# A change to a kernel

A Trainium2 kernel in raw Bass. Each change is traced through the code before it is run; then its result is given, and at the end why.

## The inputs

From the reference program:

~~~python
D_MODEL = 1024
BATCH = 1
SEQ = 256
DEPTH = 1
DEC_BATCH = 8
DEC_SEQ = 1
PAST_LEN = 2048
PAGE_SIZE = 128
N_HEADS = 16
QK_NOPE = 64
QK_ROPE = 32
QK_DIM = QK_NOPE + QK_ROPE
V_HEAD = 64
Q_LORA = 384
KV_LORA = 256
ROPE_THETA = 10000.0
CONV_CH = 1024
CONV_WIDTH = 31
CONV_BUF = CONV_WIDTH - 1
D_FF = 2816
N_BRANCH = 2
N_MOD = 9
Q_BLOCK = 128
EPS = 1e-6
IN_COLS = Q_LORA + KV_LORA + QK_ROPE + 2 * CONV_CH + N_BRANCH * D_MODEL
kernel_name = 'hybrid_mla_conformer_conv_macaron_step'
~~~

The reference program's inputs, by name, type and shape:

~~~text
x_prompt: float32 [1, 256, 1024]
x_sample: float32 [8, 1, 1024]
c_prompt: float32 [1, 1024]
c_sample: float32 [8, 1024]
cache_kv_latent: float32 [160, 128, 256]
cache_k_rope: float32 [160, 128, 32]
state_conv: float32 [8, 30, 1024]
page_table: int32 [8, 16]
w_ada: float32 [1024, 9216]
b_ada: float32 [9216]
g_norm_ffn1: float32 [1024]
w_ffn1_in: float32 [1024, 5632]
w_ffn1_out: float32 [2816, 1024]
g_norm_mix: float32 [1024]
w_in: float32 [1024, 4768]
g_q_lat: float32 [384]
w_uq: float32 [384, 16, 96]
g_q_head: float32 [96]
g_kv_lat: float32 [256]
w_uk: float32 [256, 16, 64]
w_uv: float32 [256, 16, 64]
g_k_head: float32 [96]
w_attn_out: float32 [16, 64, 1024]
w_dw: float32 [31, 1024]
b_dw: float32 [1024]
g_conv_norm: float32 [1024]
b_conv_norm: float32 [1024]
w_conv_out: float32 [1024, 1024]
w_out: float32 [1024, 1024]
g_norm_ffn2: float32 [1024]
w_ffn2_in: float32 [1024, 5632]
w_ffn2_out: float32 [2816, 1024]
~~~

## The kernel

This version passes the check below. Parts that the changes do not touch are left out, as marked.

~~~python
from contextlib import ExitStack
import numpy as np
import concourse.bass as bass
from concourse import mybir
F32 = mybir.dt.float32
F32R = mybir.dt.float32r
I32 = mybir.dt.int32
ALU = mybir.AluOpType
ACT = mybir.ActivationFunctionType
AX_X = mybir.AxisListType.X
ds = bass.ds
P = 128
# ... lines 13 to 15 left out
NB = 8
T = SEQ + NB
NT = 3
TILES = [(0, 128), (128, 128), (256, NB)]
H = 16
NOPE, ROPE, VH = 64, 32, 64
QK = NOPE + ROPE
QL, KL = 384, 256
LAT = QL + KL + ROPE
# ... lines 25 to 47 left out
def constants():
# ... lines 49 to 53 left out
    half = ROPE // 2
    inv = np.float32(10000.0) ** (-np.arange(half, dtype=np.float32) / np.float32(half))
    for t, pos in enumerate([np.arange(128), np.arange(128, 256), np.full(128, PAST)]):
# ... lines 57 to 63 left out
class Own:
    def __init__(self, eng, sem):
        self.eng, self.sem, self.n, self.i, self.step = eng, sem, 0, None, 0
    def done(self, ins):
        ins.then_inc(self.sem, 1)
        self.n += 1
    def value(self):
        return self.n if self.i is None else self.i * self.step + self.n
    def wait(self):
        self.eng.wait_ge(self.sem, self.value())
    def loop(self, i, step):
        self.i, self.step, self.at = i, step, self.n
# ... lines 76 to 78 left out
def decoder_layer(nc, x, out):
    ctx = ExitStack()
    with ctx:
# ... lines 82 to 84 left out
        def sb(name, shape, dt=F32, at=None):
            size = 4 * int(np.prod(shape[1:]))
            size = (size + 31) // 32 * 32
            if at is None:
                at = base[0]
                base[0] += size
            assert at + size <= 229344, (name, at, size)
            return nc.alloc_sbuf_tensor_at(name, shape, dt, offset=at)
# ... lines 93 to 112 left out
        table = sb("table", [1, PAGES], I32)
        ident = const[:, C_ID:C_ID + P]
        W = base[0]
        wukH = sb("wukH", [P, 2, D], F32R, at=W)
        wukL = sb("wukL", [P, 2, D], F32R, at=W + 8192)
        wukF = sb("wukF", [P, 2, D], at=W + 16384)
        wukT = sb("wukT", [P, H // 2, KL], at=W + 16384)
        wuvF = sb("wuvF", [P, 2, D], at=W + 16384)
        yH = sb("yH", [P, KT, T], F32R, at=W)
        yL = sb("yL", [P, KT, T], F32R, at=W + 8448)
        Z = W + 24576
        zbuf = sb("zbuf", [P, KT, CW - 1 + T], at=Z)
        stbuf = sb("stbuf", [P, KT, NB, CW - 1], at=Z + 9408)
        oH = sb("oH", [P, KT, T], F32R, at=Z)
        oL = sb("oL", [P, KT, T], F32R, at=Z + 8448)
        X = Z + 17088
        o = X
        crow = sb("crow", [NS, D], at=o); o += 4096
        vrow = sb("vrow", [P, P], at=o); o += 512
        dwrow = sb("dwrow", [CW, D], at=o); o += 4096
        xrow = sb("xrow", [P, 2, D], at=o); o += 8192
        xsrow = sb("xsrow", [NB, D], at=o); o += 4096
        strow = sb("strow", [120, 2, D], at=o); o += 8192
        grow = sb("grow", [1, B_N], at=o); o += 3328
        arow = sb("arow", [P, 2, 256], at=o); o += 2048
        o = X
        aH = sb("aH", [P, FT, T], F32R, at=o); o += FT * T * 4
        aL = sb("aL", [P, FT, T], F32R, at=o); o += FT * T * 4
        sg = sb("sg", [P, 2, T], at=o); o += 2112
        a32 = sb("a32", [P, 2, T], at=o); o += 2112
        o = X
        lat = sb("lat", [P, NT, LAT], at=o)
# ... lines 145 to 151 stand in the diff
        krT = sb("krT", [P, 2, P], at=o + 12544)
        nsum = sb("nsum", [P, 2, NPG, H], at=o + 13568)
        krq = sb("krq", [P, NPG, ROPE], at=o + 15616)
        ssr = sb("ssr", [P, 2, NPG], at=o + 17664)
        o += 18624
# ... lines 157 to 162 stand in the diff
        fin = sb("fin", [P, NT, D], at=o)
        o += 32768
        qtok = sb("qtok", [P, NT, H, QK], at=o)
        sS = sb("sS", [P, 2, 384], at=o + 8192)
        pS = sb("pS", [P, 2, 384], at=o + 11264)
        pTs = sb("pTs", [P, 2, 384], at=o + 14336)
        zst = sb("zst", [CW - 1 + NB, D], at=o)
        ctmp = sb("ctmp", [P, 2, T], at=o)
        sqb = sb("sqb", [P, 2, D], at=o)
        kTH = sb("kTH", [P, 2, KL], F32R, at=o + 8192)
        kTL = sb("kTL", [P, 2, KL], F32R, at=o + 10240)
        S = sb("S", [P, 2, NPG + 1, H], at=o + 12288)
        Pr = sb("Pr", [P, 2, NPG + 1, H], at=o + 14464)
        qabs = sb("qabs", [P, NB, 2, H], at=o + 17408)
        o += 18432
        vtok = sb("vtok", [P, 2, D], at=o)
        olrow = sb("olrow", [H, NB, KL], at=o)
        o += 8192
        qaH = sb("qaH", [P, NB, 2, H], F32R, at=o); o += 1024
        qaL = sb("qaL", [P, NB, 2, H], F32R, at=o); o += 1024
        qbd = sb("qbd", [P, NB, 4, H], at=o); o += 2048
        snew = sb("snew", [NB, NB, H], at=o); o += 512
        kvn = sb("kvn", [NB, KL], at=o); o += 1024
        kvTn = sb("kvTn", [P, 2, NB], at=o); o += 64
        krTn = sb("krTn", [ROPE, NB], at=o); o += 32
        qnT = sb("qnT", [P, H // 2, NB], at=o); o += 256
        qrT = sb("qrT", [P, H, NB], at=o); o += 512
        olat = sb("olat", [P, 2, H, NB], at=o); o += 1024
        krope = sb("krope", [P, NT, ROPE], at=o); o += 384
        ss6 = sb("ss6", [P, 6], at=o); o += 32
        ri6 = sb("ri6", [P, 6], at=o); o += 32
        hss = sb("hss", [P, 6, H], at=o); o += 384
        hrs = sb("hrs", [P, 6, H], at=o); o += 384
        gqk = sb("gqk", [P, 1], at=o); o += 32
        gqkb = sb("gqkb", [NB, QK], at=o); o += 384
        nm = sb("nm", [P, 2, 2], at=o); o += 32
        ls = sb("ls", [P, 2, 2], at=o); o += 32
        rl = sb("rl", [P, 2, 2], at=o); o += 32
        mx = sb("mx", [P, 2, H], at=o); o += 128
        gmx = sb("gmx", [P, 2, H], at=o); o += 128
        lsum = sb("lsum", [P, 2, H], at=o); o += 128
# ... lines 204 to 210 stand in the diff
        memz = sem("memz")
        vec_ps, gain_ps, x_ps, st_ps = map(sem, ["vec_ps", "gain_ps", "x_ps", "st_ps"])
        vec_sb, gain_sb, x_sb, st_sb = map(sem, ["vec_sb", "gain_sb", "x_sb", "st_sb"])
        wukh_done, wukl_done = sem("wukh_done"), sem("wukl_done")
        arow_done, at_ps = sem("arow_done"), sem("at_ps")
        cs_pad, cs_hi, cs_lo, qah_done = sem("cs_pad"), sem("cs_hi"), sem("cs_lo"), sem("qah_done")
        kT_ps, kTH_done, kTL_done, kn_ps, knsq_done, knsum_done = map(
            sem, ["kT_ps", "kTH_done", "kTL_done", "kn_ps", "knsq_done", "knsum_done"])
        norm_sum, norm_root = sem("norm_sum"), sem("norm_root")
        w_in = [sem(f"w_in{k}") for k in range(4)]
        w_hi, w_lo, w_used = sem("w_hi"), sem("w_lo"), sem("w_used")
        g_free = sem("g_free")
        sq_done, ssq_ps, root_done, un_done, uh_done, u_ready = map(
            sem, ["sq_done", "ssq_ps", "root_done", "un_done", "uh_done", "u_ready"])
        sg_done, prod_done, ah_done = sem("sg_done"), sem("prod_done"), sem("ah_done")
        lat_sq, lat_root, lat_ready = sem("lat_sq"), sem("lat_root"), sem("lat_ready")
# ... lines 227 to 233 stand in the diff
        def read(eng, n):
            eng.wait_ge(*((use_act, BY_ACT[n]) if n in BY_ACT else (use_dve, BY_DVE[n])))
        latH_done, latL_done, zst_done, z_free = sem("latH_done"), sem("latL_done"), sem("zst_done"), sem("z_free")
        new_sb = sem("new_sb")
        ss6_set, tok_ready, tok_sq, tok_ss, tok_root, tok_done = map(
            sem, ["ss6_set", "tok_ready", "tok_sq", "tok_ss", "tok_root", "tok_done"])
        rest_sb = sem("rest_sb")
        sc_ps, masked, nmax, exp_done, pn_done, pT_ps, pT_sb, pv_ps, o_sb = map(
            sem, ["sc_ps", "masked", "nmax", "exp_done", "pn_done", "pT_ps", "pT_sb", "pv_ps", "o_sb"])
        kv2_in = [sem(f"kv2_in{g}") for g in range(8)]
        sc2_ps, s_sb, mx_done, gmx_done, sub_done, p_done, lsum_done = map(
            sem, ["sc2_ps", "s_sb", "mx_done", "gmx_done",
                  "sub_done", "p_done", "lsum_done"])
        pg_rel, ol_done, os_ps, os_sb = map(sem, ["pg_rel", "ol_done", "os_ps", "os_sb"])
        y_done, mean_ps, yc_done, ysq_done, var_ps, ysd_done, yn_done, ysilu_done, yh_done, yl_done = map(
            sem, ["y_done", "mean_ps", "yc_done", "ysq_done", "var_ps", "ysd_done", "yn_done",
                  "ysilu_done", "yh_done", "yl_done"])
        oh_done, ol2_done = sem("oh_done"), sem("ol2_done")
        mrg_done, mh_done, ml_done = sem("mrg_done"), sem("mh_done"), sem("ml_done")
        fin_ps, fin_sb = sem("fin_ps"), sem("fin_sb")
        own_act, own_dve, own_pool = sem("own_act"), sem("own_dve"), sem("own_pool")
        written = sem("written")
        zst_out = sem("zst_out")
        n_written = [0]
        block = ctx.enter_context(nc.Block())
        def wview(w):
            return w.rearrange("(k p) n -> p k n", p=P)
        @block.sync
        def _(sp):
            def chunk(q, k, src, n_k, width, first=False):
                if not first:
                    sp.wait_ge(w_lo, 4 * q + k - 3)
# ... lines 266 to 270 left out
            sp.wait_ge(memz, 1)
# ... lines 272 to 334 left out
            sp.wait_ge(lat_ready, NT)
            for t, (t0, n) in enumerate(TILES):
# ... lines 337 to 358 left out
            sp.wait_ge(rest_sb, 5)
# ... lines 360 to 369 left out
                        pg = page(NPG * b + p)
                        sp.dma_start(kv2[:, NPG * s + p, :],
                                     x["cache_kv_latent"][ds(pg, 1), :, :].rearrange("o p n -> p (o n)")
                                     ).then_inc(kv2_in[4 * s + g], 16)
                        sp.dma_start(kr2[:, s, p, :],
                                     x["cache_k_rope"][ds(pg, 1), :, :].rearrange("o p n -> p (o n)")
                                     ).then_inc(kv2_in[4 * s + g], 16)
            sample_pages(0, 0, True)
            sample_pages(0, 1, True)
            with sp.Fori(1, 4) as i:
                sample_pages(i, 0, False)
                sample_pages(i, 1, False)
            with sp.Fori(1, 4) as i:
                gate_quad(i)
            pair_stage(Q_AO, wview(x["w_attn_out"].rearrange("h d n -> (h d) n")), 0, 4)
            pair_stage(Q_CO, wview(x["w_conv_out"]), 0, 4)
            pair_stage(Q_WO, wview(x["w_out"]), 0, 4)
            ffn_in(Q_FFN2_IN, x["w_ffn2_in"])
            ffn_out(Q_FFN2_OUT, x["w_ffn2_out"])
            for t, (t0, n) in enumerate(TILES):
                sp.wait_ge(fin_sb, t + 1)
                if t < 2:
                    put(out["y_prompt"][0, t0:t0 + n, :], fin[0:n, t, :])
                else:
                    put(out["y_sample"].rearrange("b o n -> (b o) n"), fin[0:n, t, :])
            sp.wait_ge(written, n_written[0])
            sp.wait_ge(zst_out, 32)
        @block.gpsimd
        def _(pool):
            nc.gpsimd.memset(vrow[:, :], 0.0).then_inc(memz, 1)
            nc.gpsimd.memset(ones[:, :], 1.0).then_inc(memz, 1)
# ... lines 401 to 407 stand in the diff
            for b in range(NB):
                pool.wait_ge(mx_done, b + 1)
                nc.gpsimd.partition_all_reduce(gmx[:, b % 2, :], mx[:, b % 2, :], P, bass.bass_isa.ReduceOp.max
                                               ).then_inc(gmx_done, 1)
        @block.scalar
        def _(act):
            own = Own(act, own_act)
            f = nc.scalar.activation
            def ahead(q, k, width=SLOT):
                act.wait_ge(w_used, 4 * q + k + 1)
                hi(q + 1, k, width)
            def hi(q, k, width):
                act.wait_ge(w_in[k], 16 * q + 16)
                f(wH[:, k, 0:width], raw[:, k, 0:width], ACT.Copy).then_inc(w_hi, 1)
            act.sem_inc(arow_done, 2)
            act.wait_ge(memz, 4)
            act.wait_ge(vec_ps, 1)
            f(csil[:, :, 0:NS], PS[:, 0, 0:KT * NS].rearrange("p (a b) -> p a b", b=NS), ACT.Silu).then_inc(cs_hi, 1)
            f(vecT[:, :], PS[:, 0, 72:72 + V_N], ACT.Copy)
            f(wdw[:, :, :].rearrange("p a b -> p (a b)"), PS[:, 0, 200:200 + KT * CW], ACT.Copy).then_inc(vec_sb, 1)
            act.wait_ge(cs_hi, 1)
            act.wait_ge(cs_pad, 1)
            f(csH[:, :, :], csil[:, :, :], ACT.Copy).then_inc(cs_hi, 1)
            for k in range(4):
                hi(0, k, SLOT)
            with act.Fori(0, 18) as j:
                for m in range(2):
                    for k in range(2):
                        ahead(Q_ADA + j, 2 * m + k)
                    act.wait_ge(at_ps, 2 * j + m + 1)
                    f(arow[0:NS, m, :], PS[0:NS, 4 * m, 0:256], ACT.Copy).then_inc(arow_done, 1)
            act.wait_ge(in_wuk, 16)
            f(wukH[:, :, :], wukF[:, :, :], ACT.Copy).then_inc(wukh_done, 1)
            act.wait_ge(st_ps, 1)
            for i in range(2):
                for j in range(2):
                    f(stbuf[:, 4 * j:4 * j + 4, 4 * i:4 * i + 4, :].rearrange("p f b t -> p f (b t)"),
                      PS[:, 4 + 2 * i + j, 0:480].rearrange("p (f c) -> p f c", f=4), ACT.Copy).then_inc(st_sb, 1)
            def prenorm(n):
# ... lines 447 to 451 left out
                f(uH[:, :, SEQ:T], u[:, :, SEQ:T], ACT.Copy).then_inc(uh_done, 1)
# ... lines 453 to 457 left out
            def gated_group(q, f0, func, halves):
                def go(j, b):
# ... lines 460 to 464 left out
                    if halves:
                        for m in range(2):
                            act.wait_ge(prod_done, f0 + 2 * j + m + 3)
                            f(aH[:, ds(2 * j + m, 1), :].rearrange("p o n -> p (o n)"), a32[:, m, :], ACT.Copy
# ... lines 469 to 490 left out
            for t in (2, 0, 1):
                n = TILES[t][1]
                own.wait()
                f(junk[0:n, 0:QL], PS[0:n, 2 * t, 0:QL], ACT.Square, scale=QL ** -0.5,
                  accum_out=ss6[0:n, 2 * t:2 * t + 1])
                own.done(f(junk[0:n, 512:512 + KL], PS[0:n, 2 * t + 1, 0:KL], ACT.Square, scale=KL ** -0.5,
                           accum_out=ss6[0:n, 2 * t + 1:2 * t + 2]))
            own.wait()
# ... lines 499 to 503 left out
            filled(act, 0)
            for j in range(2):
                f(latH[:, 3 + j, :], PS[:, j, 0:T], ACT.Copy).then_inc(latH_done, 1)
            for j in range(2):
                f(zst[:, 512 * j:512 * j + 512], PS[0:CW - 1 + NB, 2 + j, :], ACT.Copy).then_inc(zst_done, 1)
            filled(act, 1)
            for j in range(3):
                f(latH[:, j, :], PS[:, 4 + j, 0:T], ACT.Copy).then_inc(latH_done, 1)
            for t in range(NT):
                n = TILES[t][1]
                b = 2 * t
                filled(act, 2 + t // 2)
                i_ = f(ktok[t][0:n, :, 0:NOPE], PS[0:n, b:b + 2, :].rearrange("p a (h d) -> p (a h) d", d=NOPE),
                       ACT.Copy)
                i_.then_inc(tok_ready, 1)
            def head_sq(i, tok, n):
                act.wait_ge(tok_sq, i + 1)
                f(junk[0:n, 0:H * QK], tok, ACT.Square).then_inc(tok_ss, 1)
            def head_root(i, n):
                act.wait_ge(tok_root, 2 * i + 1)
                f(hss[0:n, i, :], hss[0:n, i, :], ACT.Sqrt, bias=epsc[0:n, :], scale=1.0 / QK).then_inc(tok_root, 1)
            for t in range(NT):
                n = TILES[t][1]
                head_sq(t, ktok[t][0:n, :, :], n)
                head_root(t, n)
            filled(act, 4)
            f(wukT[:, :, :].rearrange("p a b -> p (a b)"), PS[:, 0:4, :].rearrange("p a b -> p (a b)"),
              ACT.Copy).then_inc(use_act, 1)
            for t in range(2):
                filled(act, 5 + t)
                b = 4 * ((5 + t) % 2)
                f(kT[:, :, 128 * t:128 * t + 128], PS[0:QK, b:b + 4, :].rearrange("p a (h n) -> p (a h) n", n=128),
                  ACT.Copy).then_inc(use_act, 1)
            act.wait_ge(zst_out, 32)
            for n in range(6):
                ahead(Q_UQV + n // 4, n % 4)
                b = 4 * ((7 + n) % 2)
                for t in range(NT):
                    m = TILES[t][1]
                    i_ = f(qtok[0:m, t, :, :].rearrange("p h d -> p (h d)")[:, 256 * n:256 * n + 256],
                           PS[0:m, b + t, 0:256], ACT.Copy)
                i_.then_inc(use_act, 1)
            for n in range(2):
                ahead(Q_UQV + 1, 2 + n)
# ... lines 548 to 571 stand in the diff
                    act.wait_ge(pv_ps, hd - 1)
                f(pTs[:, hd % 2, :], PS[:, 2 + hd % 2, 0:384], ACT.Copy).then_inc(pT_sb, 1)
            for hd in range(H):
                s = hd % 2
                act.wait_ge(nmax, hd + 1)
                if hd >= 2:
                    act.wait_ge(pT_ps, hd - 1)
                    act.wait_ge(pn_done, hd - 1)
                f(pS[:, s, 0:128], sS[:, s, 0:128], ACT.Exp, bias=nm[:, s, 0:1], accum_out=ls[:, s, 0:1])
                f(pS[:, s, 128:384], sS[:, s, 128:384], ACT.Exp, bias=nm[:, s, 1:2], accum_out=ls[:, s, 1:2]
                  ).then_inc(exp_done, 1)
                if hd >= 1:
                    turned(hd - 1)
            turned(H - 1)
            def page_hi(pg, n):
                act.wait_ge(kT_ps, pg + 1)
                act.wait_ge(sc2_ps, pg + 7)
                if n % 4 == 0:
                    f(krT[:, (n // 4) % 2, :], PS[:, 0, KL:KL + P], ACT.Copy)
                f(kTH[:, n % 2, :], PS[:, n % 2, 0:KL], ACT.Copy).then_inc(kTH_done, 1)
            def page_sq(pg, n):
                act.wait_ge(kn_ps, pg + 1)
                act.wait_ge(knsum_done, pg + 1)
                f(sqb[:, n % 2, :], PS[:, 2 + 2 * (n % 2):4 + 2 * (n % 2), :], ACT.Square).then_inc(knsq_done, 1)
            def norm_roots(b, s):
                act.wait_ge(norm_sum, b + 1)
                f(nsum[:, s, :, :], nsum[:, s, :, :], ACT.Sqrt, bias=epsc[:, :], scale=1.0 / QK).then_inc(norm_root, 1)
            def probabilities(b, s):
                act.wait_ge(sub_done, b + 1)
                act.wait_ge(pg_rel, 4 * b + 4)
                f(Pr[:, s, :, :], S[:, s, :, :], ACT.Exp).then_inc(p_done, 1)
            def sequence(b, s, first=False, last=False):
# ... lines 604 to 612 left out
            act.sem_inc(knsq_done, 2)
# ... lines 614 to 622 left out
            f(olat[:, :, :, :], PS[:, 0, 0:256].rearrange("p (k b h) -> p k h b", k=2, b=NB), ACT.Copy
              ).then_inc(os_sb, 1)
            act.wait_ge(os_ps, 1)
            f(oT[:, :, SEQ:T], PS[:, 1, 0:64].rearrange("p (f b) -> p f b", b=NB), ACT.Copy).then_inc(os_sb, 1)
            for kt in range(KT):
# ... lines 628 to 631 left out
                f(oH[:, kt, :], oT[:, kt, :], ACT.Copy).then_inc(oh_done, 1)
# ... lines 633 to 650 left out
            for kt in range(KT):
                act.wait_ge(ysilu_done, kt + 1)
                f(yH[:, kt, :], u[:, kt, :], ACT.Copy).then_inc(yh_done, 1)
# ... lines 654 to 656 left out
            with act.Fori(0, 2) as j:
                for m in range(2):
# ... lines 659 to 661 left out
                    f(uH[:, ds(4 * j + 2 * m, 2), :], mrg[:, ds(4 * j + 2 * m, 2), :], ACT.Copy).then_inc(mh_done, 1)
# ... lines 663 to 669 left out
            for t in range(NT):
                n = TILES[t][1]
                act.wait_ge(fin_ps, t + 1)
                f(fin[0:n, t, :].rearrange("p (a b) -> p a b", a=2), PS[0:n, 2 * t:2 * t + 2, :], ACT.Copy
                  ).then_inc(fin_sb, 1)
        @block.vector
        def _(dve):
# ... lines 677 to 684 left out
            dve.sem_inc(kTL_done, 2)
            dve.sem_inc(knsum_done, 2)
            dve.sem_inc(g_free, 2)
            dve.sem_inc(prod_done, 2)
# ... lines 689 to 711 left out
            for n, (part, g) in enumerate(((CF1, V_G1), (CM, V_GM), (CF2, V_G2))):
# ... lines 713 to 718 left out
            own.wait()
            def prenorm(n):
# ... lines 721 to 723 left out
                own.wait()
# ... lines 725 to 727 left out
                own.wait()
                own.done(v.tensor_tensor(us, us, amod[:, n, :, 1:NS], ALU.mult))
                own.wait()
# ... lines 731 to 764 left out
            def residual(m, b, gate, g):
# ... lines 766 to 773 left out
                own.wait()
# ... lines 775 to 784 left out
            dve.sem_inc(ah_done, 2)
# ... lines 786 to 795 left out
            own.wait()
            def rotate(dst, src, t, n, heads):
                half = ROPE // 2
# ... lines 799 to 804 left out
                own.done(v.tensor_tensor(b_[:, :, 0:half], src[:, :, half:ROPE], bc(sin[:, 0:half]), ALU.mult))
                own.done(v.tensor_tensor(b_[:, :, half:ROPE], src[:, :, 0:half], bc(sin[:, half:ROPE]), ALU.mult))
                own.wait()
                return v.tensor_tensor(dst, a, b_, ALU.add)
            for i, t in enumerate((2, 0, 1)):
# ... lines 810 to 818 left out
                rotate(krope[0:n, t:t + 1, :], PS[0:n, 2 * t + 1, KL:KL + ROPE].unsqueeze(1), t, n, 1
                       ).then_inc(lat_ready, 1)
            dve.wait_ge(lat_ready, NT)
            own.done(v.tensor_copy(kvn[:, :], lat[0:NB, 2, QL:QL + KL]))
            with dve.Fori(0, 2) as i:
                for n in range(2):
# ... lines 825 to 834 left out
                    dve.sem_inc(g_free, 1)
# ... lines 836 to 842 left out
            own.wait()
            dve.sem_inc(use_dve, 1)
# ... lines 845 to 848 left out
            own.done(v.tensor_copy(krTn[:, :], PS[0:ROPE, 7, 0:NB]))
            dve.wait_ge(latL_done, 5)
            own.wait()
            dve.sem_inc(use_dve, 1)
            own.done(v.tensor_tensor(gqk[:, :], vecT[:, V_GQH:V_GQH + 1], vecT[:, V_GKH:V_GKH + 1], ALU.mult))
            own.done(v.tensor_tensor(gqkb[:, :], gbc[0:NB, B_GQH:B_GQH + QK], gbc[0:NB, B_GKH:B_GKH + QK], ALU.mult))
            own.wait()
            own.done(v.tensor_scalar(gqkb[:, :], gqkb[:, :], SCALE, None, ALU.mult))
            v.tensor_scalar(gqk[:, :], gqk[:, :], SCALE, None, ALU.mult).then_inc(rest_sb, 1)
            def head_norm(i, tok3, n, scale_tok=True):
                dve.wait_ge(tok_ss, i + 1)
                v.tensor_reduce(hss[0:n, i, :], junk[0:n, 0:H * QK].rearrange("p (h d) -> p h d", h=H),
                                AX_X, ALU.add).then_inc(tok_root, 1)
                dve.wait_ge(tok_root, 2 * i + 2)
                own.done(v.reciprocal(hrs[0:n, i, :], hss[0:n, i, :]))
                own.wait()
                if scale_tok:
                    return v.tensor_tensor(tok3, tok3, hrs[0:n, i, :].unsqueeze(2).to_broadcast([n, H, QK]), ALU.mult)
            for t in range(NT):
                n = TILES[t][1]
                dve.wait_ge(tok_ready, t + 1)
                own.done(v.tensor_copy(ktok[t][0:n, :, NOPE:QK], krope[0:n, t, :].unsqueeze(1).to_broadcast([n, H, ROPE])))
                own.wait()
                if t >= 1:
                    dve.sem_inc(use_dve, 1)
                dve.sem_inc(tok_sq, 1)
                i_ = head_norm(t, ktok[t][0:n, :, :], n, t < 2)
                if t < 2:
                    i_.then_inc(tok_done, 1)
            for n_ in range(6):
                ahead(Q_UQV + n_ // 4, n_ % 4)
            for n_ in range(2):
# ... lines 881 to 893 stand in the diff
                    own.done(i_)
                    own.wait()
                    own.done(v.tensor_tensor(qtok[0:n, t, :, :], qtok[0:n, t, :, :],
                                             gqkb[:, :].unsqueeze(1).to_broadcast([n, H, QK]), ALU.mult))
                    own.wait()
                    own.done(v.tensor_copy(qnrow[:, :, :], qtok[0:n, t, :, 0:NOPE]))
                    for r in range(4):
# ... lines 901 to 928 stand in the diff
                if hd >= 2:
                    dve.wait_ge(exp_done, hd - 1)
                v.tensor_tensor(sS[:, s, :], PS[:, s, 0:384], const[:, C_MASK:C_MASK + 384], ALU.add
                                ).then_inc(masked, 1)
                dve.wait_ge(masked, hd + 1)
                v.tensor_reduce(nm[:, s, 0:1], sS[:, s, 0:128], AX_X, ALU.max, negate=True)
                v.tensor_reduce(nm[:, s, 1:2], sS[:, s, 128:384], AX_X, ALU.max, negate=True).then_inc(nmax, 1)
            mask_max(0)
            for hd in range(H):
                s = hd % 2
                if hd + 1 < H:
                    mask_max(hd + 1)
                dve.wait_ge(exp_done, hd + 1)
                own.done(v.reciprocal(rl[:, s, :], ls[:, s, :]))
                own.wait()
                v.tensor_scalar(pS[:, s, 0:128], pS[:, s, 0:128], rl[:, s, 0:1], None, ALU.mult)
                v.tensor_scalar(pS[:, s, 128:384], pS[:, s, 128:384], rl[:, s, 1:2], None, ALU.mult
                                ).then_inc(pn_done, 1)
                if hd >= 2 and hd % 2 == 0:
                    dve.wait_ge(pv_ps, hd)
                    v.tensor_copy(oT[:, hd // 2 - 1, 0:SEQ], PS[:, 4 + (hd // 2 - 1) % 2, 0:SEQ]).then_inc(o_sb, 1)
            dve.wait_ge(pv_ps, H)
            v.tensor_copy(oT[:, H // 2 - 1, 0:SEQ], PS[:, 4 + (H // 2 - 1) % 2, 0:SEQ]).then_inc(o_sb, 1)
            def page_lo(pg, n):
                dve.wait_ge(kTH_done, pg + 1)
                v.tensor_tensor(kTL[:, n % 2, :], PS[:, n % 2, 0:KL], kTH[:, n % 2, :].bitcast(F32), ALU.subtract
                                ).then_inc(kTL_done, 1)
            def page_sum(pg, n, s):
                dve.wait_ge(knsq_done, pg + 3)
                v.tensor_reduce(nsum[:, s, n, :], sqb[:, n % 2, :].rearrange("p (h d) -> p h d", h=H),
                                AX_X, ALU.add).then_inc(knsum_done, 1)
            def raw_scores(b, s):
# ... lines 961 to 964 left out
            def rope_squares(b, s):
                kr = kr2[:, s, :, :]
                own.wait()
                own.done(v.tensor_tensor(krq[:, :, :], kr, kr, ALU.mult))
                own.wait()
                own.done(v.tensor_reduce(ssr[:, s, :], krq[:, :, :], AX_X, ALU.add))
            def norm_sums(b, s):
                own.wait()
# ... lines 973 to 976 left out
            def scores(b, s):
                dve.wait_ge(norm_root, b + 1)
                ns = nsum[:, s, :, :]
                own.done(v.reciprocal(ns, ns))
                own.done(v.tensor_copy(S[0:NB, s, NPG, :], snew[:, ds(b, 1), :].rearrange("p o h -> p (o h)")))
                own.wait()
                dve.wait_ge(s_sb, b + 2)
                own.done(v.tensor_tensor(S[:, s, 0:NPG, :], S[:, s, 0:NPG, :], ns, ALU.mult))
                own.wait()
                v.tensor_reduce(mx[:, s, :], S[:, s, :, :].rearrange("p j h -> p h j"), AX_X, ALU.max
                                ).then_inc(mx_done, 1)
# ... lines 988 to 996 left out
            def latent_out(b):
                dve.wait_ge(pg_rel, 4 * b + 12)
                own.wait()
                own.done(v.reciprocal(rden[:, :], PS[0:H, 7, KL:KL + 1]))
                own.wait()
                v.tensor_scalar(olrow[:, ds(b, 1), :].rearrange("p o n -> p (o n)"), PS[0:H, 7, 0:KL], rden[:, :], None,
                                ALU.mult).then_inc(ol_done, 1)
            def tap(f_, t):
# ... lines 1005 to 1007 left out
                own.wait()
# ... lines 1009 to 1012 left out
            def sequence(b, s, first=False, last=False):
                for n in range(NPG):
# ... lines 1015 to 1021 left out
                    if not first:
                        if n == 0:
                            norm_sums(b - 1, 1 - s)
                        if n == 1:
                            scores(b - 1, 1 - s)
# ... lines 1027 to 1036 left out
            dve.sem_inc(s_sb, 1)
            dve.sem_inc(p_done, 2)
            dve.sem_inc(ol_done, 1)
            dve.wait_ge(memz, 6)
# ... lines 1041 to 1050 left out
            scores(7, 1)
# ... lines 1052 to 1058 left out
            own.wait()
            own.done(v.tensor_reduce(ys, dtmp[:, :, :, :], AX_X, ALU.add))
            zn = dtmp[:, 0, :, 0:KT].rearrange("p b f -> p f b")
            own.wait()
            own.done(v.tensor_tensor(zn, zbuf[:, :, CW - 1 + SEQ:CW - 1 + T],
                                     wdw[:, :, CW - 1:CW].to_broadcast([P, KT, NB]), ALU.mult))
            own.wait()
            own.done(v.tensor_tensor(ys, ys, zn, ALU.add))
            own.wait()
# ... lines 1068 to 1070 left out
            dve.sem_inc(z_free, 1)
# ... lines 1072 to 1084 left out
            own.wait()
# ... lines 1086 to 1103 left out
            with dve.Fori(0, 2) as j:
                own.loop(j, 2)
                for m in range(2):
# ... lines 1107 to 1113 left out
                    own.wait()
# ... lines 1115 to 1131 left out
        def _(pe):
# ... lines 1133 to 1138 left out
            def pair(q, ks, kts, banks, mov, nk):
                for i, (dq, k) in enumerate(ks):
                    pe.wait_ge(w_lo, 4 * (q + dq) + k + 1)
                    k0, k1 = kts[i]
                    for m in range(2):
                        for kt in range(k0, k1):
                            c = slice((kt - k0) * 256 + 128 * m, (kt - k0) * 256 + 128 * m + 128)
# ... lines 1146 to 1148 left out
            pe.wait_ge(memz, 4)
# ... lines 1150 to 1156 left out
            pe.sem_inc(at_ps, 2)
            pe.wait_ge(vec_sb, 1)
            pe.wait_ge(cs_lo, 1)
            def mod_rows(j, m):
                pe.wait_ge(arow_done, 2 * j + m + 1)
                for i in range(2):
                    k = 2 * m + i
                    pe.wait_ge(w_lo, 4 * (Q_ADA + j) + k + 1)
                    for kt in range(4):
                        c = slice(256 * kt, 256 * kt + 256)
# ... lines 1167 to 1189 left out
            for kt in range(KT):
                if kt >= 4:
                    pe.wait_ge(x_sb, kt - 3)
                c = slice(P * kt, P * kt + P)
# ... lines 1194 to 1239 left out
            for kt in range(KT):
                q, k = Q_QKV + kt // 4, kt % 4
                pe.wait_ge(w_lo, 4 * q + k + 1)
                for t, (t0, n) in enumerate(TILES):
# ... lines 1244 to 1252 left out
            pe.wait_ge(lat_ready, NT)
# ... lines 1254 to 1257 left out
            for j in range(2):
                for t, (t0, n) in enumerate(TILES):
# ... lines 1260 to 1264 left out
            for j in range(3):
                for t, (t0, n) in enumerate(TILES):
                    tr(PS[:, 4 + j, t0:t0 + n], lat[0:n, t, 128 * j:128 * j + 128], ident[0:n, 0:n])
            tr(PS[0:ROPE, 7, 0:NB], krope[0:NB, 2, :], ident[0:NB, 0:NB]).then_inc(use_ps, 1)
            for t, (t0, n) in enumerate(TILES):
                if t == 0:
                    pe.wait_ge(wukl_done, 1)
                    pe.wait_ge(latL_done, 2)
                    read(pe, 0)
                if t == 2:
                    read(pe, 1)
# ... lines 1276 to 1283 left out
            read(pe, 2)
            for j in range(H // 2):
                for kt in range(2):
                    at = KL * j + 128 * kt
                    i_ = tr(PS[:, at // 512, at % 512:at % 512 + 128], wukF[:, kt, 128 * j:128 * j + 128], ident)
            i_.then_inc(use_ps, 1)
            def by_head(use, tok):
                b = 4 * (use % 2)
                for hd in range(H):
                    i_ = tr(PS[0:QK, b + hd // 4, 128 * (hd % 4):128 * (hd % 4) + 128], tok[:, hd, :], ident)
                i_.then_inc(use_ps, 1)
            for t in range(2):
                read(pe, 3 + t)
                pe.wait_ge(tok_done, t + 1)
                by_head(5 + t, ktok[t])
            pe.wait_ge(latL_done, 5)
            for n_ in range(6):
                q, k = Q_UQV + n_ // 4, n_ % 4
                read(pe, 5 + n_)
                pe.wait_ge(w_lo, 4 * q + k + 1)
                b = 4 * ((7 + n_) % 2)
                for t, (t0, n) in enumerate(TILES):
                    for kt in range(3):
                        i_ = product(PS[0:n, b + t, 0:256], (latH[:, kt, t0:t0 + n], latL[:, kt, t0:t0 + n]),
                                     (wH[:, k, 256 * kt:256 * kt + 256], wL[:, k, 256 * kt:256 * kt + 256]),
                                     kt == 0, kt == 2)
                i_.then_inc(w_used, 1)
            read(pe, 11)
            for n_ in range(2):
                pe.wait_ge(w_lo, 4 * (Q_UQV + 1) + 2 + n_ + 1)
                for t in range(2):
                    for kt in range(2):
                        c = slice(512 * kt, 512 * kt + 512)
                        i_ = product(PS[:, 4 + 2 * n_ + t, :],
# ... lines 1318 to 1336 stand in the diff
                for hd in range(H):
                    a = slice(64 * (hd % 2), 64 * (hd % 2) + 64)
                    at = 64 * kt + NB * (hd // 2)
# ... lines 1340 to 1351 stand in the diff
                    pe.wait_ge(masked, hd - 1)
                mm(PS[:, b, 0:128], qT[:, hd, 0:128], kT[:, hd, 0:128], start=True, stop=True)
                mm(PS[:, b, 128:384], qT[:, hd, 128:256], kT[:, hd, :], start=True, stop=True).then_inc(sc_ps, 1)
            def turn_probs(hd):
                b = 2 + hd % 2
                pe.wait_ge(pn_done, hd + 1)
                if hd >= 2:
                    pe.wait_ge(pT_sb, hd - 1)
                for j in range(3):
                    c = slice(128 * j, 128 * j + 128)
                    i_ = tr(PS[:, b, c], pS[:, hd % 2, c], ident)
                i_.then_inc(pT_ps, 1)
            def values(hd):
                b = 4 + (hd // 2) % 2
                a = slice(64 * (hd % 2), 64 * (hd % 2) + 64)
                vc = slice(VH * hd, VH * hd + VH)
                pe.wait_ge(pT_sb, hd + 1)
                if hd % 2 == 0 and hd >= 4:
                    pe.wait_ge(o_sb, hd // 2 - 1)
                mm(PS[a, b, 0:SEQ], vtok[:, 0, vc], pTs[:, hd % 2, 0:SEQ], start=True, stop=False)
                mm(PS[a, b, 128:SEQ], vtok[:, 1, vc], pTs[:, hd % 2, SEQ:384], start=False, stop=True
                   ).then_inc(pv_ps, 1)
# ... lines 1374 to 1382 stand in the diff
            values(H - 1)
            def turn(use, s, n, pg):
                if n % 4 == 0:
                    pe.wait_ge(kv2_in[4 * s + n // 4], 128 * use + 128)
                pe.wait_ge(kTL_done, pg + 1)
                if n % 4 == 0:
                    tr(PS[:, 0, KL:KL + P], kr2[:, s, n:n + 4, :].rearrange("p a b -> p (a b)"), ident)
                tr(PS[:, n % 2, 0:128], kv2[:, NPG * s + n, 0:128], ident)
                tr(PS[:, n % 2, 128:256], kv2[:, NPG * s + n, 128:256], ident).then_inc(kT_ps, 1)
            def keys(b, n, pg):
                s = n % 2
                pe.wait_ge(kTL_done, pg + 3)
                pe.wait_ge(knsq_done, pg + 1)
                for c in range(2):
                    for kt in range(2):
                        a = slice(128 * kt, 128 * kt + 128)
                        w = slice(512 * c, 512 * c + 512)
                        i_ = product(PS[:, 2 + 2 * s + c, :], (kTH[:, s, a], kTL[:, s, a]),
                                     (wukH[:, kt, w], wukL[:, kt, w]), kt == 0, kt == 1)
                i_.then_inc(kn_ps, 1)
                if n == 0:
                    pe.wait_ge(s_sb, b + 1)
                if n % 4 == 0:
                    mm(PS[:, 6, H * n:H * n + 4 * H], krT[:, (n // 4) % 2, :],
                       qbd[:, ds(b, 1), :, :].rearrange("p o j h -> p (o j h)"), start=True, stop=False)
                for kt in range(2):
                    a = slice(128 * kt, 128 * kt + 128)
                    i_ = product(PS[:, 6, H * n:H * n + H], (kTH[:, s, a], kTL[:, s, a]),
                                 (qaH[:, ds(b, 1), kt, :].rearrange("p o h -> p (o h)"),
                                  qaL[:, ds(b, 1), kt, :].rearrange("p o h -> p (o h)")),
                                 False, kt == 1 and n % 4 == 3)
                i_.then_inc(sc2_ps, 1)
# ... lines 1415 to 1452 left out
            for hd in range(H):
                a = slice(64 * (hd % 2), 64 * (hd % 2) + 64)
# ... lines 1455 to 1480 left out
            for t, (t0, n) in enumerate(TILES):
# ... lines 1482 to 1488 left out
OUTPUTS = [("y_prompt", (1, SEQ, D)), ("y_sample", (NB, 1, D)), ("kv_latent_prompt", (1, SEQ, KL)),
           ("k_rope_prompt", (1, SEQ, ROPE)), ("conv_state_prompt", (1, CW - 1, D)),
           ("kv_latent_sample", (NB, 1, KL)), ("k_rope_sample", (NB, 1, ROPE)),
# ... lines 1492 to 1504 left out
~~~

## The check

Each version is built for the chip and then run in the instruction-level simulator with its race detector on. The run must end, and the outputs must be finite and agree with the reference within bounds. A version can fail by a data race, a semaphore race, a deadlock, NaN or inf, wrong values, a read of memory that it has not written, or a refusal by the build. The simulator fills memory that was never written with NaN and refuses most reads of bytes that still belong to an earlier tile.

## Change 1, to the kernel above

~~~diff
--- before.py
+++ after.py
@@ -145,7 +145,7 @@
         latH = sb("latH", [P, LT, T], F32R, at=o + 8064)
         latL = sb("latL", [P, LT, T], F32R, at=o + 8064 + 5280)
         ropet = sb("ropet", [P, 2, H, ROPE], at=o + 8064)
-        qnrow = sb("qnrow", [NB, H, NOPE], at=o + 8064)
+        qnrow = sb("qnrow", [NB, H, NOPE], at=o + 12160)
         oT = sb("oT", [P, KT, T], at=o)
         mrg = sb("mrg", [P, KT, T], at=o + 8448)
         kr2 = sb("kr2", [P, 2, NPG, ROPE], at=o + 8448)
@@ -157,6 +157,7 @@
         qT = sb("qT", [QK, H, SEQ], at=o)
         kT = sb("kT", [QK, H, SEQ], at=o + 16384)
         ktok = [sb(f"ktok{t}", [P, H, QK], at=a) for t, a in enumerate([o, o + 6144, o + 16384])]
+        qr4 = sb("qr4", [NB, H, 4, ROPE], at=o)
         kv2 = sb("kv2", [P, 2 * NPG, KL], at=o)
         sig = sb("sig", [P, 2 * KT, T], at=o)
         dtmp = sb("dtmp", [P, KT, NB, CW - 1], at=o)
@@ -204,7 +205,6 @@
         rden = sb("rden", [H, 1], at=o); o += 32
         tmp8 = sb("tmp8", [P, 2, NB], at=o); o += 64
         junk = u[:, :, :].rearrange("p a b -> p (a b)")
-        qr4 = junk[0:NB, 0:2048].rearrange("p (h r d) -> p h r d", h=H, r=4)
         PS = ctx.enter_context(nc.psum_tensor("PS", [P, 8, 512], F32))
         in_vec, in_gain, in_wuk, in_x, in_st, in_wuv = map(
             sem, ["in_vec", "in_gain", "in_wuk", "in_x", "in_st", "in_wuv"])
@@ -227,7 +227,7 @@
         use_ps = sem("use_ps")
         use_act, use_dve = sem("use_act"), sem("use_dve")
         FILLED = {n: i + 1 for i, n in enumerate([0, 1, 2, 3, 4, 5, 6, 14, 15, 16, 17, 18])}
-        BY_ACT = {n: i + 1 for i, n in enumerate([4, 5, 6, 7, 8, 9, 10, 11, 12, 13, 14, 15, 17])}
+        BY_ACT = {n: i + 1 for i, n in enumerate([4, 5, 6, 7, 8, 9, 10, 11, 12, 13, 15, 17, 18])}
         BY_DVE = {n: i + 1 for i, n in enumerate([0, 1, 2, 3])}
         def filled(eng, n):
             eng.wait_ge(use_ps, FILLED[n])
@@ -401,7 +401,6 @@
             nc.gpsimd.memset(epsc[:, :], EPS).then_inc(memz, 1)
             nc.gpsimd.memset(arow[:, :, :], 0.0)
             nc.gpsimd.memset(zbuf[:, :, 0:CW - 1], 0.0).then_inc(memz, 1)
-            pool.wait_ge(tok_done, 5)
             nc.gpsimd.memset(qbd[:, :, :, :], 0.0).then_inc(memz, 1)
             pool.wait_ge(pv_ps, H)
             nc.gpsimd.memset(S[:, :, NPG, :], NEG).then_inc(memz, 1)
@@ -548,24 +547,25 @@
             for t in range(2):
                 i_ = f(vtok[:, t, :].rearrange("p (c n) -> p c n", c=2), PS[:, 4 + t:8:2, :], ACT.Copy)
             i_.then_inc(use_act, 1)
-            for t in range(NT):
+            for i, t in enumerate((2, 0, 1)):
                 n = TILES[t][1]
-                head_sq(NT + t, qtok[0:n, t, :, :].rearrange("p h d -> p (h d)"), n)
-                head_root(NT + t, n)
+                if t == 1:
+                    filled(act, 15)
+                    for m in range(2):
+                        i_ = f(qabs[:, :, :, m:H:2],
+                               PS[:, 4 + m, 0:128].rearrange("p (k h b) -> p b k h", k=2, h=H // 2), ACT.Copy)
+                    i_.then_inc(use_act, 1)
+                    act.wait_ge(use_act, BY_ACT[15])
+                    f(qaH[:, :, :, :], qabs[:, :, :, :], ACT.Copy).then_inc(qah_done, 1)
+                head_sq(NT + i, qtok[0:n, t, :, :].rearrange("p h d -> p (h d)"), n)
+                head_root(NT + i, n)
             for t in range(2):
-                filled(act, 14 + t)
+                filled(act, 17 + t)
                 if t == 0:
                     act.wait_ge(rest_sb, 1)
-                b = 4 * ((14 + t) % 2)
+                b = 4 * ((17 + t) % 2)
                 f(qT[:, :, 128 * t:128 * t + 128], PS[0:QK, b:b + 4, :].rearrange("p a (h n) -> p (a h) n", n=128),
                   ACT.Copy, scale=gqk[0:QK, :]).then_inc(use_act, 1)
-            filled(act, 17)
-            for m in range(2):
-                i_ = f(qabs[:, :, :, m:H:2], PS[:, 4 + m, 0:128].rearrange("p (k h b) -> p b k h", k=2, h=H // 2),
-                       ACT.Copy)
-            i_.then_inc(use_act, 1)
-            act.wait_ge(use_act, BY_ACT[17])
-            f(qaH[:, :, :, :], qabs[:, :, :, :], ACT.Copy).then_inc(qah_done, 1)
             def turned(hd):
                 act.wait_ge(pT_ps, hd + 1)
                 if hd >= 2:
@@ -881,13 +881,25 @@
                 ahead(Q_UQV + 1, 2 + n_)
             for n_ in range(7, 14):
                 read(dve, n_)
-            for t in range(NT):
+            def samples_q():
+                filled(dve, 14)
+                own.done(v.tensor_copy(qnT[:, :, :], PS[:, 0, 0:64].rearrange("p (a b) -> p a b", b=NB)))
+                own.done(v.tensor_copy(qrT[:, :, :], PS[:, 0, 64:192].rearrange("p (a b) -> p a b", b=NB)))
+                own.wait()
+                dve.sem_inc(rest_sb, 1)
+                dve.wait_ge(memz, 5)
+                for j in range(4):
+                    a = slice(32 * j, 32 * j + 32)
+                    own.done(v.tensor_copy(qbd[a, :, j, :].rearrange("p b h -> p h b"), qrT[a, :, :]))
+                own.wait()
+                dve.sem_inc(rest_sb, 1)
+            for i, t in enumerate((2, 0, 1)):
                 n = TILES[t][1]
                 part = qtok[0:n, t, :, NOPE:QK]
                 own.done(rotate(part, part, t, n, H))
                 own.wait()
                 dve.sem_inc(tok_sq, 1)
-                i_ = head_norm(NT + t, qtok[0:n, t, :, :], n)
+                i_ = head_norm(NT + i, qtok[0:n, t, :, :], n)
                 if t < 2:
                     i_.then_inc(tok_done, 1)
                 else:
@@ -901,28 +913,19 @@
                         own.done(v.tensor_copy(qr4[:, :, r, :], qtok[0:n, t, :, NOPE:QK]))
                     own.wait()
                     dve.sem_inc(tok_done, 1)
-            filled(dve, 16)
-            own.done(v.tensor_copy(qnT[:, :, :], PS[:, 0, 0:64].rearrange("p (a b) -> p a b", b=NB)))
-            own.done(v.tensor_copy(qrT[:, :, :], PS[:, 0, 64:192].rearrange("p (a b) -> p a b", b=NB)))
-            own.wait()
-            dve.sem_inc(rest_sb, 1)
-            dve.wait_ge(memz, 5)
-            for j in range(4):
-                a = slice(32 * j, 32 * j + 32)
-                own.done(v.tensor_copy(qbd[a, :, j, :].rearrange("p b h -> p h b"), qrT[a, :, :]))
-            own.wait()
-            dve.sem_inc(rest_sb, 1)
+                if t == 0:
+                    samples_q()
             dve.wait_ge(qah_done, 1)
             v.tensor_tensor(qaL[:, :, :, :], qabs[:, :, :, :], qaH[:, :, :, :].bitcast(F32), ALU.subtract
                             ).then_inc(rest_sb, 1)
-            filled(dve, 18)
+            filled(dve, 16)
             own.done(v.tensor_tensor(snew[:, :, :], PS[0:NB, 0, 0:128].rearrange("p (b h) -> p b h", b=NB),
                                      hrs[0:NB, 2, :].unsqueeze(1).to_broadcast([NB, NB, H]), ALU.mult))
             own.wait()
+            dve.sem_inc(rest_sb, 1)
             own.done(v.tensor_tensor(snew[:, :, :], snew[:, :, :],
                                      const[0:NB, C_NEW:C_NEW + 128].rearrange("p (b h) -> p b h", b=NB), ALU.add))
             own.wait()
-            dve.sem_inc(rest_sb, 1)
             def mask_max(hd):
                 s = hd % 2
                 dve.wait_ge(sc_ps, hd + 1)
@@ -1318,19 +1321,15 @@
                                      (latH[:, 3 + kt, 128 * t:128 * t + 128], latL[:, 3 + kt, 128 * t:128 * t + 128]),
                                      (wH[:, 2 + n_, c], wL[:, 2 + n_, c]), kt == 0, kt == 1)
                 i_.then_inc(w_used, 1)
-            for t in range(2):
-                read(pe, 12 + t)
-                pe.wait_ge(tok_done, 3 + t)
-                by_head(14 + t, qtok[:, t, :, :])
-            read(pe, 14)
-            pe.wait_ge(tok_done, 5)
+            read(pe, 12)
+            pe.wait_ge(tok_done, 3)
             for j in range(H // 2):
                 tr(PS[:, 0, NB * j:NB * j + NB], qnrow[:, 2 * j:2 * j + 2, :].rearrange("p a d -> p (a d)"), ident[0:NB, 0:NB])
             for hd in range(H):
                 i_ = tr(PS[:, 0, 64 + NB * hd:64 + NB * hd + NB],
                         qr4[:, hd, :, :].rearrange("p r d -> p (r d)"), ident[0:NB, 0:NB])
             i_.then_inc(use_ps, 1)
-            read(pe, 15)
+            read(pe, 13)
             pe.wait_ge(rest_sb, 2)
             read(pe, 4)
             for kt in range(2):
@@ -1340,12 +1339,17 @@
                     i_ = mm(PS[:, 4 + hd % 2, at:at + NB], wukT[a, hd // 2, 128 * kt:128 * kt + 128], qnT[a, hd // 2, :],
                             start=True, stop=True)
             i_.then_inc(use_ps, 1)
-            read(pe, 17)
+            read(pe, 15)
             for kt in range(2):
                 mm(PS[0:NB, 0, 0:128], kvTn[:, kt, :], qabs[:, :, kt, :], start=(kt == 0), stop=False)
             mm(PS[0:NB, 0, 0:128], krTn[:, :], qrT[0:ROPE, :, :].rearrange("p h b -> p b h"), start=False, stop=True
                ).then_inc(use_ps, 1)
-            pe.wait_ge(rest_sb, 5)
+            for t in range(2):
+                if t == 1:
+                    pe.wait_ge(rest_sb, 5)
+                pe.wait_ge(tok_done, 4 + t)
+                by_head(17 + t, qtok[:, t, :, :])
+            read(pe, 18)
             def scores(hd):
                 b = hd % 2
                 if hd >= 2:
@@ -1374,9 +1378,10 @@
             pe.sem_inc(sc2_ps, 8)
             pe.sem_inc(pg_rel, 8)
             scores(0)
+            scores(1)
             for hd in range(H):
-                if hd + 1 < H:
-                    scores(hd + 1)
+                if hd + 2 < H:
+                    scores(hd + 2)
                 turn_probs(hd)
                 if hd >= 1:
                     values(hd - 1)
~~~

### Trace

1. Hunks in order.
 - `qnrow` moves from o+8064 to o+12160.
 - `qr4` leaves `junk` and becomes an 8192-byte buffer at the base of `qT`.
 - BY_ACT becomes [4..13, 15, 17, 18].
 - Pool loses `wait_ge(tok_done, 5)` before the `qbd` memset.
 - ACT takes q tiles in the order 2, 0, 1, evacuates `qabs` before tile 1, and uses 17/18 for `qT`.
 - DVE gets `samples_q` after t=0; `snew` waits on fill 16, and its fifth `rest_sb` moves between the two `snew` operations.
 - PE reorders uses 14 to 18.
 - The attention loop issues scores two heads ahead.

2. Are the fill counts right? FILLED gives 14→8, 15→9, 16→10, 17→11, 18→12. PE's `use_ps` increments now come in the order: qnrow/qr4 transposes 8, qabs products 9, snew products 10, by_head(17) 11, by_head(18) 12. They match. ACT's `use_act`: wukT 1, kT 2 and 3, six qtok groups 4 to 9, vtok 10, qabs 11, qT 12 and 13. BY_ACT has 13→10, 15→11, 17→12, 18→13. They match.

3. `tok_done`: keys give 1, 2; q tile 2 gives 3 through `dve.sem_inc(tok_done, 1)`; tiles 0 and 1 give 4 and 5. PE waits 3, then `4 + t`. `rest_sb`: gqk 1, two in `samples_q` 2 and 3, qaL 4, snew 5, all from DVE. PE's waits for 2 and 5 name the intended points.

4. Is `qnrow` clear of `ropet`? `ropet` is 2*16*32*4 = 4096 bytes, o+8064 to o+12160; `qnrow` runs o+12160 to o+16256. Rotating tile 0 while PE transposes `qnrow` touches no shared byte. `qnrow` lies over latH and latL (o+8064 to o+18624). Their last readers are the V products of use 13, and DVE passed `read(dve, 13)`, whose ACT copy follows those products. Next tenants: kr2 ends at o+12544 and is loaded after `sp.wait_ge(rest_sb, 5)`, which follows `filled(dve, 14)`; krT, nsum and krq belong to the page phase. Closed.

5. Does `qr4` hit live key data? Its 8192 bytes cover ktok0 and the first 2048 bytes of ktok1. PE reads those in by_head(5) and (6); ACT passed those fills before raising `use_act` to 2 and 3, and DVE has waited for 10 by `read(dve, 13)`. ACT's `qT` write over `qr4` follows `filled(act, 17)`, and the Trainium skill's TensorE page states that matmuls start and complete in program order, so the `qr4` transposes have ended. The name `qr4` has the same four dimensions in all uses.

6. Junk: `qr4` used to sit where tile 0's `head_sq` now writes, which the move cures. Each new `head_sq` waits `tok_sq`, raised only after DVE finished the preceding reduce. Indices NT+i run 3, 4, 5, so `tok_root` waits climb in order. `hrs[0:NB, 2, :]` is still the sample key's root, unaffected by the q order.

7. `qabs` occupies qtok+17408 to 18432, inside tile 2's qtok (12288 to 18432). ACT now writes it before tile 1 is squared. Fill 15 follows PE's `tok_done` 3 wait, hence DVE's copies to `qnrow` and `qr4`; tile 1 ends at 12288. No live byte is lost.

8. Is there a cycle among the engines? DVE finishes tile 2 and raises `tok_done` to 3. Tile 0 runs with ACT's square and root, then `filled(dve, 14)`: PE needs only `read(pe, 12)` and `tok_done` 3. DVE raises `rest_sb` to 2, PE makes qabs, ACT at t=1 passes fill 15, writes qabs and qaH, then squares tile 1, for which DVE has raised `tok_sq` to 6. PE passes `read(pe, 15)` and makes snew. DVE passes `qah_done`, then fill 16, then raises 5, and PE makes by_head(18). No link points back.

9. Banks. Use 14 in bank 0: use 12 occupied 0 to 2, closed by `read(pe, 12)`. Use 15 in banks 4 and 5: V results, `read(pe, 13)`. Use 16 in bank 0: DVE's two copies precede `rest_sb` 2. by_head(17) in 4 to 7: qabs was read, per `read(pe, 15)`. by_head(18) in 0 to 3: DVE's `snew` read is behind `rest_sb` 5, moved to just after that read's `own.wait()`. The second snew operation reads only SBUF, and the printed reader of `snew` is DVE itself. Scores in banks 0 and 1 follow `read(pe, 18)`, which also covers both halves of `qT`.

10. What did Pool's removed wait protect? From X, qbd starts at 18624+32768+18432+8192+2048 = 80064; staging ends at 34560 and the FFN buffers at 50688, so neither reaches it. Nothing printed uses qbd earlier; DVE's writes wait `memz` 5. Increments remain Pool's own, in queue order: zbuf is fourth and qbd fifth. The S memset keeps `pv_ps` H.

11. Scores ahead. scores(0) and scores(1) take separate banks. In trip 0, scores(2) waits `masked` 1, the read of head 0. In trip h, scores(h+2) waits `masked` h+1; mask h needs exp(h-2), which needs turn_probs(h-4) and, through `turned(h-4)`, values(h-6). DVE's own order before mask h also needs pv_ps up to h-2 for even h, values(h-3). PE has issued turn_probs(h-1) and values(h-2) by then. At h=7, mask 7 needs at most values(4), while values(5) is issued. At h=13 scores(15) is last; trips 14 and 15 issue none. sS reuse remains under `exp_done`.

12. The page-load waits around kv2, which overlays qT, are in left-out lines; `rest_sb` 5 still follows the last use of `ropet` and `qnrow`. The wuvF load over wukT is also unseen; qabs products now come earlier in the order.

13. No printed line yields a fault. The riskiest new access is the early reuse of bank 0 by by_head(18) beside DVE's snew read, closed by `pe.wait_ge(rest_sb, 5)` under t == 1; next is `qr4` over ktok, closed by `read(dve, n_)`. The version is expected to pass.

Verdict before the run: it passes the check (chance of passing: 87 in 100).

### Result

The version passed the check.

## Why change 1 passed

A near version deadlocked:

~~~text
DeadlockException: Deadlock detected!
simulate(): machine quiescent with 23 timeline(s) still parked — deadlock:
  core 0 I-2288: parked on SemWait { wait: SyncWait { sync_type: semaphore, id: 164, ant_name: Some("tok_done"), wait_mode: sem_ge_imm, wait_value: Some(5), wait_reg: None }, receive_overhead_ns: 35 }
  core 0 I-2876: parked on SemWait { wait: SyncWait { sync_type: semaphore, id: 161, ant_name: Some("tok_sq"), wait_mode: sem_ge_imm, wait_value: Some(6), wait_reg: None }, receive_overhead_ns: 8 }
[cut]
~~~

From that version to this one:

~~~diff
--- before.py
+++ after.py
@@ -402,5 +402,4 @@
             nc.gpsimd.memset(arow[:, :, :], 0.0)
             nc.gpsimd.memset(zbuf[:, :, 0:CW - 1], 0.0).then_inc(memz, 1)
-            pool.wait_ge(tok_done, 5)
             nc.gpsimd.memset(qbd[:, :, :, :], 0.0).then_inc(memz, 1)
             pool.wait_ge(pv_ps, H)
~~~

The risk is the deadlock that the near version ran into. `samples_q()` is called under `if t == 0`, so DVE meets `dve.wait_ge(memz, 5)` before tile 1. The fifth `memz` increment is Pool's `qbd` memset. In the passing version nothing printed stands between the fourth increment and that memset, so `memz` reaches 5 whatever DVE does.

The near version kept `pool.wait_ge(tok_done, 5)` ahead of the memset. By then `tok_done` is 4: keys 1 and 2, sample tile 3, tile 0 gives 4. The fifth comes from tile 1, behind DVE's wait. Pool waits for DVE and DVE for Pool.

The message fits. `tok_done` 5 is likely Pool's wait, since PE stops earlier at `pe.wait_ge(rest_sb, 5)`. `tok_sq` 6 is likely ACT's `head_sq` for tile 1: ACT passed fill 15 because `rest_sb` 2 is raised before the `memz` wait. DVE's own parked wait is cut off.

In the kernel before change 1 the same Pool wait was harmless, because all three q tiles ended before DVE waited on `memz`. The rule, read from the code: a wait must not depend on an increment queued behind it.

On a chip. No chip run of this version is shown, and a pass in the simulator leaves that open.

The trace in hindsight. The forecast was right. Step 8 decided it, together with step 10, but the closing was incomplete: step 8 walks DVE through `samples_q` to `tok_sq` 6 without `dve.wait_ge(memz, 5)`, the one link that closed the ring in the near version. Step 10 does name that wait and the fifth `memz` increment, but only asks which bytes the removed Pool wait guarded. Step 13 accordingly ranks bank 0 and `qr4` as riskiest. Recounted: `use_ps`, `use_act`, `tok_done`, `rest_sb`, the byte sums 80064, 34560 and 50688, and the scores schedule all hold. Step 12 leaves the kv2 and wuvF waits to left-out lines; the pass settles both for the simulator only.

To carry over. When a block with a semaphore wait moves earlier on its engine, list what the engine supplying that increment waits for first, and check that none of it now comes from behind the moved block.
